# A change to a kernel

A Trainium2 kernel in raw Bass. Each change is traced through the code before it is run; then its result is given, and at the end why.

## The inputs

From the reference program:

~~~python
D_MODEL = 1024
BATCH = 1
SEQ = 256
DEPTH = 2
N_EVEN = (DEPTH + 1) // 2
N_ODD = DEPTH // 2
HEAD_DIM = 64
ATT_HEADS = 8
ATT_WIDTH = ATT_HEADS * HEAD_DIM
DILATED_BRANCHES = ((128, 1), (512, 4), (2048, 16))
ATT_QBLOCK = 64
ROPE_THETA = 10000.0
SGU_GROUPS = 8
SGU_DIM = 64
SGU_WIDTH = SGU_GROUPS * SGU_DIM
SGU_CHUNK = 128
IN_WIDTH = 3 * ATT_WIDTH + 2 * SGU_WIDTH
MIX_WIDTH = ATT_WIDTH + SGU_WIDTH
S5_GROUP = 16
S5_GROUPS = D_MODEL // S5_GROUP
S5_STATE = 64
PEER_HEADS = 8
PEER_QDIM = 256
PEER_HALF = PEER_QDIM // 2
PEER_NKEYS = 128
PEER_EXPERTS = PEER_NKEYS * PEER_NKEYS
PEER_TOPK = 16
PEER_TBLOCK = 128
RMS_EPS = 1e-6
LN_EPS = 1e-5
kernel_name = 'hybrid_dilated_sgu_s5_peer'
_drawn_inputs = setup_inputs
def setup_inputs(seed: int = 0) -> dict:
    key = jax.random.key(seed)
    ks = iter(jax.random.split(key, 32))
    def nrm(shape, scale):
        return scale * jax.random.normal(next(ks), shape, jnp.float32)
    n = jnp.arange(S5_STATE, dtype=jnp.float32)
    return {
        'x': nrm((BATCH, SEQ, D_MODEL), 1.0),
        'norm_mix_g': 1.0 + nrm((DEPTH, D_MODEL), 0.02),
        'norm_ffn_g': 1.0 + nrm((DEPTH, D_MODEL), 0.02),
        'final_norm_g': 1.0 + nrm((D_MODEL,), 0.02),
        'mix_w_in': nrm((N_EVEN, D_MODEL, IN_WIDTH), D_MODEL ** -0.5),
        'sgu_norm_g': 1.0 + nrm((N_EVEN, SGU_GROUPS, SGU_DIM), 0.02),
        'sgu_w': nrm((N_EVEN, SGU_GROUPS, SGU_CHUNK, SGU_CHUNK), SGU_CHUNK ** -0.5),
        'sgu_b': 1.0 + nrm((N_EVEN, SGU_GROUPS, SGU_CHUNK), 0.02),
        'mix_w_out': nrm((N_EVEN, MIX_WIDTH, D_MODEL), MIX_WIDTH ** -0.5),
        's5_lambda_re': -0.5 + nrm((N_ODD, S5_GROUPS, S5_STATE), 0.01),
        's5_lambda_im': math.pi * n + nrm((N_ODD, S5_GROUPS, S5_STATE), 0.01),
        's5_b_re': nrm((N_ODD, S5_GROUPS, S5_STATE, S5_GROUP), (2 * S5_GROUP) ** -0.5),
        's5_b_im': nrm((N_ODD, S5_GROUPS, S5_STATE, S5_GROUP), (2 * S5_GROUP) ** -0.5),
        's5_c_re': nrm((N_ODD, S5_GROUPS, S5_GROUP, S5_STATE), S5_STATE ** -0.5),
        's5_c_im': nrm((N_ODD, S5_GROUPS, S5_GROUP, S5_STATE), S5_STATE ** -0.5),
        's5_d': nrm((N_ODD, D_MODEL), 1.0),
        's5_log_step': jax.random.uniform(next(ks), (N_ODD, S5_GROUPS), jnp.float32,
                                          minval=math.log(1e-3), maxval=math.log(1e-1)),
        'glu_w': nrm((N_ODD, D_MODEL, D_MODEL), D_MODEL ** -0.5),
        'glu_b': nrm((N_ODD, D_MODEL), 0.01),
        'peer_wq': nrm((DEPTH, D_MODEL, PEER_HEADS * PEER_QDIM), D_MODEL ** -0.5),
        'peer_subkeys': nrm((DEPTH, 2, PEER_NKEYS, PEER_HALF), PEER_HALF ** -0.5),
        'peer_u': nrm((DEPTH, PEER_EXPERTS, D_MODEL), D_MODEL ** -0.5),
        'peer_v': nrm((DEPTH, PEER_EXPERTS, D_MODEL), PEER_HEADS ** -0.5),
    }
def setup_inputs(seed=0):
    import zlib
    import numpy as np
    out = dict(_drawn_inputs(seed))
    spreads = {}
    factors = {'final_norm_g': 27.582,
     'sgu_norm_g': 8.797,
     's5_lambda_re': 200.0,
     'glu_b': 32.29,
     'sgu_b': 2.926,
     's5_lambda_im': 31.84,
     's5_b_re': 38.728,
     's5_b_im': 38.32,
     's5_c_re': 41.056,
     's5_c_im': 39.984,
     's5_log_step': 36.016,
     'norm_ffn_g': 2.69}
    for name, (base, spread) in spreads.items():
        noise = np.random.default_rng([zlib.crc32(name.encode()), seed]).standard_normal(out[name].shape)
        drawn = base * np.exp(spread * noise) if base else spread * noise
        out[name] = __import__('jax').numpy.asarray(drawn.astype(out[name].dtype))
    for name, factor in factors.items():
        out[name] = (out[name] * factor).astype(out[name].dtype)
    return out
~~~

## The kernel

This version passes the check below. Parts that the changes do not touch are left out, as marked.

~~~python
import math
from contextlib import ExitStack
import concourse.bass as bass
from concourse import mybir
ALU = mybir.AluOpType
ACT = mybir.ActivationFunctionType
AX = mybir.AxisListType
F32 = mybir.dt.float32
U32 = mybir.dt.uint32
P = 128
SEQ = 256
D = 1024
T = SEQ // P
KC = D // P
HEADS, HD = 8, 64
AW = HEADS * HD
BANK = 512
# ... lines 18 to 26 stand in the diff
RMS_EPS, LN_EPS = 1e-6, 1e-5
SCALE = HD ** -0.5
LOWEST = -3.0e38
ROUND = 12582912.0
TWO_PI_HI = 6.28125
TWO_PI_LO = 2 * math.pi - 6.28125
# ... lines 33 to 41 stand in the diff
GLU_USE = [12, 18]
Q_USE = {(0, 0): 2, (0, 1): 3, (0, 2): 4, (0, 3): 7, (1, 3): 8, (1, 0): 9, (1, 1): 10, (1, 2): 11,
# ... lines 44 to 62 stand in the diff
        work[n + slot // TOPK].setdefault(slot % TOPK, []).extend(stages)
    def query(n, slot, phase, b):
        at(n, slot, ("q_mm", phase, b, 0, 3))
        at(n, slot + 1, ("q_mm", phase, b, 3, 6))
        at(n, slot + 2, ("q_mm", phase, b, 6, 8))
        at(n, slot + 3, ("q_in", phase, b))
        at(n, slot + 4, ("q_turn", phase, b))
        at(n, slot + 6, ("q_copy", phase, b))
# ... lines 71 to 82 stand in the diff
        at(n, slot + 2, (name, *which, 6, 8))
# ... lines 84 to 92 stand in the diff
    at(1, 3, ("sgu_norm", 1))
    at(1, 4, ("sgu_mm", 1))
    at(1, 5, ("sgu_gate", 1))
    attention(1, 6, 1)
# ... lines 97 to 104 stand in the diff
    at(3, 7, ("w_sum", 1, 1))
    norm(3, 8, 3)
    query(3, 14, 0, 3)
# ... lines 108 to 114 left out
    for t in range(T):
# ... lines 116 to 121 left out
        for c in range(KC):
            slot = 11 + 10 * c
# ... lines 124 to 143 left out
        for b in range(4):
            query(g, 103 + 6 * b, 2 + t, b)
    at(24, 2, ("y_sum", 6))
    norm(24, 3, 8)
    return work
WORK = between()
LAST = [("y_sum", 7), ("norm_sq", 9), ("norm_ms", 9), ("norm_sd", 9), ("norm_h", 9)]
C_ID, C_CNT, C_NEG, C_COS, C_SIN, C_NSIN, C_IOTA, C_TIME, C_HPI, C_ONE = 0, 128, 512, 896, 960, 1024, 1088, 1104, 1232, 1233
C_ALL = 1361
def trunk(nc, x_in, vecs, cols_in, cst_in, w_in, sgu_g, sgu_wT, sgu_bT, w_out, s5_par, s5_b, s5_c, glu_w, wq, skT, uv_tab,
          out):
    with ExitStack() as ctx:
        def sb(name, shape, dt=F32):
            return ctx.enter_context(nc.sbuf_tensor(name, shape, dt))
        def sem(name):
            return ctx.enter_context(nc.semaphore(name))
        x = sb("x", [P, T, D])
        h = sb("h", [P, T, D])
# ... lines 162 to 169 stand in the diff
        ncs, gsum, grec = ([tiny[:, 8 + 2 * i + e:9 + 2 * i + e] for e in range(2)] for i in range(3))
        sq_warm = tiny[:, 14:15]
        rings = sb("rings", [P, 8 * 2 * D])
        wst = sb("wst", [P, 2, KC, BANK])
        mem = sb("mem", [P, 9472])
        dgs = sb("dgs", [P, KC * BANK])
        scr = sb("scr", [P, 2048])
        sgw = sb("sgw", [P, D])
        ps = ctx.enter_context(nc.psum_tensor("ps", [P, 8, BANK], F32))
        def four(bank):
            return ps[:, bank, :].rearrange("p (a s) -> p a s", a=4)
# ... lines 181 to 183 left out
        cos_t = cst[:, C_COS:C_COS + 64].rearrange("p (t k) -> p t k", t=T)
        sin_t = cst[:, C_SIN:C_SIN + 64].rearrange("p (t k) -> p t k", t=T)
        nsin_t = cst[:, C_NSIN:C_NSIN + 64].rearrange("p (t k) -> p t k", t=T)
        iota16 = cst[:, C_IOTA:C_IOTA + 16]
# ... lines 188 to 195 stand in the diff
        def part(start, size, pattern="p (a s) -> p a s", **dims):
            ap = mem[:, start:start + size]
            return ap.rearrange(pattern, **dims) if dims else ap
        akT, aqT = part(0, 1024, a=4), part(1024, 1024, a=4)
        vv, zu, zg = (part(2048 + 1024 * i, 1024, a=T) for i in range(3))
        E = [part(5120 + BANK * i, BANK) for i in range(2)]
        PT = [part(6144 + BANK * i, BANK) for i in range(2)]
        sg_tmp, sg_gain = (part(7168 + BANK * i, BANK) for i in range(2))
        rot_a, rot_b = (part(8448 + BANK * i, BANK) for i in range(2))
# ... lines 205 to 215 stand in the diff
        top = sb("top", [P, 2, TOPK])
        top_i = sb("top_i", [P, 2, TOPK], U32)
        top_f = sb("top_f", [P, 2, TOPK])
# ... lines 219 to 241 left out
        ld_x = [sem(f"ld_x{t}") for t in range(T)]
        ld_id, ld_win0b, ld_cst, ld_sgu, ld_sk, ld_s5, ld_c, ld_b, st_out = (
            sem(n) for n in ("ld_id", "ld_win0b", "ld_cst", "ld_sgu", "ld_sk", "ld_s5", "ld_c", "ld_b", "st_out"))
        ld_win = [sem(f"ld_win{n}") for n in range(5)]
# ... lines 246 to 252 stand in the diff
         p_done, pT_done, pT_act, sp_done, o_done, mix_done, mT_done, mT_act, mT_dve) = (sem(n) for n in (
             "z_done", "z_dve", "z_act", "sgm_ok", "qkT_done", "qT_act", "kT_dve", "lnv_done", "lsd_done", "g_done",
             "sc_done", "nm_done", "ex_done", "p_done", "pT_done", "pT_act", "sp_done", "o_done", "mix_done",
             "mT_done", "mT_act", "mT_dve"))
        (qs_act, qt_done, qt_dve, s_done, s_act, idx_ok, cs_ok, exp_ok, share_ok, dot_ok, v_done, diag_ok) = (
            sem(n) for n in ("qs_act", "qt_done", "qt_dve", "s_done", "s_act", "idx_ok", "cs_ok", "exp_ok",
                             "share_ok", "dot_ok", "v_done", "diag_ok"))
        (dt_ok, th_ok, dec_ok, thr_ok, cs5_ok, n_ok, csn_ok, b_ok, bT_done, bT_act, whole_ok, frac_ok, tab_ok, xs_done,
         w_ok, d_ok, cz_zero, cz_ok, yc_done, g_ok, gT_done, sig_ok) = (
             sem(n) for n in (
# ... lines 263 to 268 left out
        def bc(ap, dims):
            at = dims.index(None)
            for _ in range(at):
                ap = ap.unsqueeze(1)
# ... lines 273 to 278 stand in the diff
            c = 2 * (b if p == 0 else (b + 1) % 4)
            return slice(c, c + 2)
        def z_evacs(zi, on_dve):
            return sum((n < 2) == on_dve for _, n in Z_ORDER[:zi])
        @block.sync
        def _(sp):
            def load_vec(v):
                if v:
                    sp.wait_ge(h_done, 2 * v)
                r = VEC_ROW[v]
                sp.dma_start(vec[:, :], vecs[r:r + 1, :].to_broadcast([P, D])).then_inc(ld_vec, 16)
            def load_row(t):
                sp.wait_ge(tab_ok, KC * (t + 1))
                sp.dma_start(glu_row, vecs[6:7, :]).then_inc(ld_row, 16)
# ... lines 293 to 296 left out
            def load_w(*which):
                for w in which:
                    if w >= 2:
                        last_use = w - 2 + (w - 2 >= SHARED_USE - 1)
                        sp.wait_ge(w_used, last_use + 1)
# ... lines 302 to 305 left out
            def load_win(n, k0=0, k1=KC):
                sem_ = ld_win0b if k0 else ld_win[n]
                sp.dma_start(win[n][:, k0:k1, :], w_v[:, k0:k1, n * BANK:(n + 1) * BANK]).then_inc(sem_, 16)
            sp.dma_start(x[:, 0, :], x_in[0:P, :]).then_inc(ld_x[0], 16)
            sp.dma_start(ident, cst_in[:, C_ID:C_ID + P]).then_inc(ld_id, 16)
            sp.dma_start(cols[:, :], cols_in).then_inc(ld_col, 16)
# ... lines 312 to 314 left out
            sp.dma_start(cst[:, P:], cst_in[:, P:]).then_inc(ld_cst, 16)
            sp.dma_start(x[:, 1, :], x_in[P:2 * P, :]).then_inc(ld_x[1], 16)
# ... lines 317 to 319 left out
            sp.dma_start(sgw[:, :], sgu_wT).then_inc(ld_sgu, 16)
            sp.dma_start(sg_gain, sgu_g.to_broadcast([P, AW])).then_inc(ld_sgu, 16)
            sp.dma_start(sgb[:, :], sgu_bT).then_inc(ld_sgu, 16)
            sp.dma_start(s5p[:, :], s5_par).then_inc(ld_s5, 16)
            load_w(0, 1)
            load_vec(0)
            sp.dma_start(sk[:, :, :, :], skT).then_inc(ld_sk, 16)
            load_w(2, 3, 4, 5, 6)
            sp.wait_ge(sp_done, T)
# ... lines 329 to 334 stand in the diff
            load_w(11, 12)
            load_row(0)
            load_w(13, 14, 15, 16, 17, 18)
# ... lines 338 to 341 left out
            for t in range(T):
                sp.wait_ge(h_done, 5 + t)
                sp.dma_start(out[t * P:(t + 1) * P, :], h[:, t, :]).then_inc(st_out, 16)
            sp.wait_ge(st_out, 16 * T)
        @block.gpsimd
        def _(pool):
# ... lines 348 to 351 left out
            for g in range(GROUPS * TOPK):
# ... lines 353 to 355 left out
                if g < RING and g % 2 == 0:
                    pool.wait_ge(z_done, 6 + g // 2)
                if g >= RING:
                    pool.wait_ge(v_done, g - RING + 1)
                nc.gpsimd.indirect_dma_start(
                    out=ring[g % RING], out_offset=None, in_=uv_tab,
                    in_offset=bass.IndirectOffsetOnAxis(ap=idx[n % 4][:, s:s + 1], axis=0)).then_inc(got[g % RING], 16)
        @block.scalar
        def _(act):
            A = nc.scalar
            def warm():
# ... lines 367 to 404 stand in the diff
            def s5_dec():
                act.wait_ge(th_ok, 1)
                A.activation(dec, lrdt, ACT.Exp).then_inc(dec_ok, 1)
            def qkT_copy(t):
                act.wait_ge(qkT_done, 2 * t + 1)
                A.activation(aqT[:, :, t * P:(t + 1) * P], four(2), ACT.Copy).then_inc(qT_act, 1)
            def att_exp(a):
                t, units = att_units(a)
                keys = P * (t + 1)
                for i, (h0, nh) in enumerate(units):
                    act.wait_ge(nm_done, 2 * a + i + 1)
                    for j in range(nh):
                        c = 8 * t + h0 + 2 * j
                        e = E[i][:, j * keys:(j + 1) * keys]
                        ins = A.activation(e, e, ACT.Exp, bias=negmax[:, c:c + 1])
                    ins.then_inc(ex_done, 1)
            def att_pT_copy(a):
                for i in range(2):
                    act.wait_ge(pT_done, 2 * a + i + 1)
                    A.activation(PT[i], ps[:, 2 + i, :], ACT.Copy).then_inc(pT_act, 1)
# ... lines 425 to 431 stand in the diff
                k = Q_ORDER.index((p, b))
                act.wait_ge(w_used, Q_USE[p, b] + 1)
# ... lines 434 to 440 stand in the diff
                cols = score_cols(p, b)
                if p > 0:
                    last = cols.stop if p == 1 else PH * (p - 1) + 2 * b + 2
                    act.wait_ge(idx_ok, last)
                A.activation(S[:, cols, :], ps[:, 3, :].rearrange("p (a s) -> p a s", a=2),
                             ACT.Copy).then_inc(s_act, 1)
            def s5_trig():
# ... lines 448 to 451 left out
                A.activation(cs_, ab, ACT.Sin, bias=half_pi, scale=-1.0).then_inc(cs5_ok, 1)
# ... lines 453 to 456 left out
                A.activation(cos_n, cos_n, ACT.Sin, bias=half_pi, scale=-TURN).then_inc(csn_ok, 1)
            def s5_bT_copy():
                for b in range(4):
                    act.wait_ge(bT_done, b + 1)
                    A.activation(bT[:, 4 * b:4 * b + 4, :], four(b), ACT.Copy).then_inc(bT_act, 1)
# ... lines 462 to 468 left out
            def s5_tables(t, c):
# ... lines 470 to 476 left out
                A.activation(tab[ci % 2][:, 0, :, :], tab[ci % 2][:, 0, :, :], ACT.Sin, bias=half_pi,
                             scale=-TURN).then_inc(tab_ok, 1)
# ... lines 479 to 487 left out
            def s5_cmat(t, c):
# ... lines 489 to 494 left out
                for g in range(2):
                    half = slice(64 * g, 64 * g + 64)
                    for v, (r, sign) in enumerate(((0, 1.0), (0, -1.0), (1, -1.0))):
                        A.activation(cmat[ci % 2][half, :, v, 16 * g:16 * g + 16], c_raw[half, r, 4 * c:4 * c + 4, :],
                                     ACT.Copy, scale=sign).then_inc(cz_ok, 1)
                A.activation(one_diag[:, :], ident, ACT.Copy, scale=d_skip[:, c:c + 1]).then_inc(dd_ok, 1)
            def s5_gelu(t, half):
                act.wait_ge(yc_done, KC * t + 4 * (half + 1))
                A.activation(hTs[t][:, 4 * half:4 * half + 4, :], four(4 + 2 * t + half),
                             ACT.Gelu_apprx_tanh).then_inc(g_ok, 1)
            def glu_sig(t, b):
                act.wait_ge(w_used, GLU_USE[t] + b + 1)
                A.activation(gate[:, b * BANK:(b + 1) * BANK], ps[:, 2 + b, :], ACT.Tanh, scale=0.5).then_inc(sig_ok, 1)
            def gate_exp(n):
# ... lines 509 to 511 left out
                A.activation(gexp[n % 2][:, :], cs[n % 2][:, :], ACT.Exp, bias=ncs[n % 2],
                             accum_out=gsum[n % 2]).then_inc(exp_ok, 1)
            def weights(g):
# ... lines 515 to 522 stand in the diff
                A.activation(gel[i][:, every], dots[i][:, every], ACT.Gelu_apprx_tanh)
                act.drain()
                for c in cols:
                    A.activation(wgt[i][:, c], gel[i][:, c], ACT.Copy, scale=share[i][:, c])
                act.drain()
# ... lines 528 to 534 stand in the diff
                for name, *args in stages:
                    if name in stage:
                        stage[name](*args)
# ... lines 538 to 548 left out
        def _(pe):
            PE = nc.tensor
            moved = {}
            def banks_2_3():
                for what in moved:
                    pe.wait_ge(*moved[what])
            def wait_hT(m):
                pe.wait_ge(hT_act, m + 1)
                pe.wait_ge(hT_dve, m + 1)
            def turn(bank, src, done):
                for a in range(4):
                    ins = PE.transpose(ps[:, bank, a * P:(a + 1) * P], src[:, a * P:(a + 1) * P], ident)
                ins.then_inc(done, 1)
            def product(bank, lhs, rhs, done, k0=0, k1=KC, halves=False):
                for k in range(k0, k1):
                    if halves and k == KC // 2:
                        pe.wait_ge(ld_win0b, 16)
                    ins = PE.matmul(ps[:, bank, :], lhs[:, k, :], rhs[:, k, :], start=(k == 0), stop=(k == KC - 1))
                if k1 == KC:
                    ins.then_inc(done, 1)
            def stream(bank, t, use, k0=0, k1=KC):
                w = block_of(use)
# ... lines 571 to 607 stand in the diff
                    pe.wait_ge(pT_act, 2)
                    banks_2_3()
                for w in range(2):
                    turn(2 + w, qk[w], qkT_done)
                moved["q"], moved["k"] = (qT_act, t + 1), (kT_dve, t + 1)
            def att_scores(a):
# ... lines 614 to 617 left out
                for i, (h0, nh) in enumerate(units):
                    for j in range(nh):
                        hd = h0 + 2 * j
                        r = slice(HD * (hd % 2), HD * (hd % 2) + HD)
                        ins = PE.matmul(ps[:, i, j * keys:(j + 1) * keys], aqT[r, hd // 2, t * P:(t + 1) * P],
                                        akT[r, hd // 2, 0:keys], start=True, stop=True)
                    ins.then_inc(sc_done, 1)
            def att_pT(a):
                banks_2_3()
                for i in range(2):
                    pe.wait_ge(p_done, 2 * a + i + 1)
                    turn(2 + i, E[i], pT_done)
# ... lines 630 to 635 stand in the diff
                        hd = h0 + 2 * j
                        for kt in range(t + 1):
                            blk = j * (t + 1) + kt
                            ins = PE.matmul(ps[:, 6, hd * HD:(hd + 1) * HD], PT[i][:, blk * P:(blk + 1) * P],
                                            vv[:, kt, hd * HD:(hd + 1) * HD], start=(kt == 0), stop=(kt == t))
                ins.then_inc(o_done, 1)
# ... lines 642 to 663 stand in the diff
                    wait_hT(Q_NORM[p])
                    banks_2_3()
                stream(2, p % T, Q_USE[p, b], k0, k1)
            def q_turn(p, b):
                k = Q_ORDER.index((p, b))
                banks_2_3()
                pe.wait_ge(qs_act, k + 1)
                turn(3, qs, qt_done)
                moved["qs"] = (qs_act, k + 1)
            def q_score(p, b):
# ... lines 674 to 676 left out
                for a in range(4):
                    ins = PE.matmul(ps[:, 3, a * P:(a + 1) * P], qT[:, a, :], sk[:, p // T, a % 2, :], start=True, stop=True)
                ins.then_inc(s_done, 1)
                moved["scores"] = (s_act, k + 1)
            def s5_bT():
                pe.wait_ge(b_ok, 1)
                banks_2_3()
                for b in range(4):
                    for a in range(4):
                        c, r = (4 * b + a) // 2, a % 2
                        ins = PE.transpose(ps[:, b, a * P:(a + 1) * P],
# ... lines 688 to 690 left out
            def s5_in(t, c):
# ... lines 692 to 698 left out
                for r in range(2):
                    for j in range(4):
                        rows = slice(32 * j, 32 * j + 32)
                        at = 2 * P * (c % 2) + P * r
                        ins = PE.matmul(ps[:, j, at:at + P], bT[rows, 2 * c + r, :], hTs[t][rows, c, :],
                                        start=True, stop=True)
                ins.then_inc(xs_done, 1)
            def s5_out(t, c):
# ... lines 707 to 710 left out
                bank, cols_ = 4 + 2 * t + c // 4, slice(P * (c % 4), P * (c % 4) + P)
# ... lines 712 to 714 left out
                for q, (z_, r, v) in enumerate(terms):
                    for j in range(4):
                        ins = PE.matmul(ps[32 * j:32 * j + 32, bank, cols_], m[:, j, v, :], z_[:, r, j, :],
                                        start=False, stop=(q == 3))
                ins.then_inc(yc_done, 1)
            def gate_T(t, b):
                pe.wait_ge(g_ok, 2 * t + b + 1)
                for a in range(4):
                    ins = PE.transpose(ps[:, b, a * P:(a + 1) * P], hTs[t][:, 4 * b + a, :], ident)
                ins.then_inc(gT_done, 1)
            def glu_mm(t, b, k0, k1):
                pe.wait_ge(g_ok, 2 * t + 1 + (k1 > 4))
# ... lines 727 to 733 left out
                for k in range(k0, k1):
                    ins = PE.matmul(ps[:, 2 + b, :], hTs[t][:, k, :], wst[:, w % 2, k, :], start=False, stop=(k == KC - 1))
                if k1 == KC:
# ... lines 737 to 744 stand in the diff
                    ins = PE.matmul(ps[64 * b:64 * b + 64, 4 + 2 * t + half, :], diag[rows, g % DIAGS, rows],
                                    ring[g % RING][rows, D + b * BANK:D + (b + 1) * BANK],
                                    start=(g % (PH * TOPK) == 0), stop=(g % (PH * TOPK) == PH * TOPK - 1))
                ins.then_inc(v_done, 1)
            stage = dict(norm_T=norm_T, z=z, qk_turn=qk_turn, att_scores=att_scores, att_pT=att_pT, att_o=att_o, sgu_mm=sgu_mm,
                         mix_T=mix_T, w_mm=w_mm, q_mm=q_mm, q_turn=q_turn, q_score=q_score, s5_bT=s5_bT, s5_in=s5_in,
# ... lines 751 to 764 left out
        def _(dve):
            V = nc.vector
            def norm_ms(m):
                t = NORM_T[m]
                dve.wait_ge(sq_done, m + 1)
                V.tensor_scalar(ms[:, t:t + 1], ss[:, t:t + 1], 1.0 / D, RMS_EPS, ALU.mult, ALU.add).then_inc(ms_done, 1)
            def norm_r(m):
                t = NORM_T[m]
# ... lines 773 to 800 stand in the diff
            def z_out(zi):
                t, w = Z_ORDER[zi]
# ... lines 803 to 809 stand in the diff
                V.tensor_tensor(b4[:, :, 0, :], z4[:, :, 1, :], bc(nsin_t[:, t, :], [HEADS, None]), ALU.mult)
                V.tensor_tensor(b4[:, :, 1, :], z4[:, :, 0, :], bc(sin_t[:, t, :], [HEADS, None]), ALU.mult)
# ... lines 812 to 814 left out
                V.tensor_tensor(qk[w], rot_a, rot_b, ALU.add).then_inc(z_dve, 1)
# ... lines 816 to 833 left out
            def qkT_copy(t):
                dve.wait_ge(qkT_done, 2 * t + 2)
                V.tensor_copy(akT[:, :, t * P:(t + 1) * P], four(3)).then_inc(kT_dve, 1)
            def att_max(a):
                t, units = att_units(a)
                for i, (h0, nh) in enumerate(units):
                    cols = slice(8 * t + h0, 8 * t + h0 + 2 * nh - 1, 2)
# ... lines 841 to 846 left out
            def att_den(a):
                t, units = att_units(a)
                for i, (h0, nh) in enumerate(units):
                    cols = slice(8 * t + h0, 8 * t + h0 + 2 * nh - 1, 2)
# ... lines 851 to 855 left out
            def sgu_var(t):
# ... lines 857 to 868 left out
            def sgu_norm(t):
# ... lines 870 to 877 left out
            def sgu_gate(t):
                dve.wait_ge(sp_done, t + 1)
                dve.wait_ge(z_act, 3 + 3 * t)
# ... lines 881 to 887 stand in the diff
                V.reciprocal(rden[:, 8 * t:8 * t + 8], den[:, 8 * t:8 * t + 8])
                dve.drain()
# ... lines 890 to 896 stand in the diff
                dve.wait_ge(w_used, WOUT_USE[t] + b + 1)
                residual(t, b, ps[:, 2 + b, :])
            def q_copy(p, b):
                k = Q_ORDER.index((p, b))
                dve.wait_ge(qt_done, k + 1)
                if k > 0:
                    dve.wait_ge(s_done, k)
                V.tensor_copy(qT, four(3)).then_inc(qt_dve, 1)
            def y_sum(r):
                phase = (2, 4, 6, 7).index(r)
                t = phase % T
                dve.wait_ge(v_done, TOPK * PH * (phase + 1))
                for b in range(2):
                    for half in range(2):
                        xs = x[64 * half:64 * half + 64, t, b * BANK:(b + 1) * BANK]
                        ins = V.tensor_tensor(xs, xs, ps[64 * b:64 * b + 64, 4 + 2 * t + half, :], ALU.add)
                    ins.then_inc(x_done, 1)
            def s5_n():
# ... lines 915 to 924 left out
            def s5_k():
# ... lines 926 to 948 left out
            def s5_scaled(r):
# ... lines 950 to 953 left out
                for g in range(2):
                    half = slice(64 * g, 64 * g + 64)
                    ins = V.tensor_tensor(bs[half, :, r, :, g, :],
# ... lines 957 to 971 left out
            def s5_rot(t, c):
                ci = KC * t + c
                if ci == KC:
                    dve.wait_ge(csn_ok, 1)
                    zr, zi = z_last[:, 0, :], z_last[:, 1, :]
# ... lines 977 to 1001 left out
            def s5_scan(t, c):
                dve.wait_ge(dt5_ok, KC * t + c + 1)
                for r in range(2):
                    w = by_cos[:, r, :, :].rearrange("p j s -> p (j s)")
                    ins = V.tensor_tensor_scan(w, decay.rearrange("p j s -> p (j s)"), w, 0.0, ALU.mult, ALU.add)
# ... lines 1007 to 1078 left out
            def dot_product(g):
                n, s, t = g // TOPK, g % TOPK, g // TOPK // PH % T
                u = ring[g % RING][:, 0:D]
                dve.wait_ge(got[g % RING], 16 * (g // RING + 1))
                V.tensor_tensor_reduce(out=u, in0=u, in1=h[:, t, :], scale=1.0, scalar=0.0, op0=ALU.mult, op1=ALU.add,
# ... lines 1084 to 1090 stand in the diff
                          route_gate=route_gate)
            def run(stages):
                for name, *args in stages:
# ... lines 1094 to 1131 left out
def kernel(x, norm_mix_g, norm_ffn_g, final_norm_g, mix_w_in, sgu_norm_g, sgu_w, sgu_b, mix_w_out, s5_lambda_re,
# ... lines 1133 to 1138 left out
    def states(v):
        v = a(v)
        v = v.reshape((32, 2, 64) + v.shape[2:])
        return v.transpose((1, 2, 0) + tuple(range(3, v.ndim))).reshape((P, 32) + v.shape[3:])
    log_step = np.broadcast_to(a(s5_log_step)[0][:, None], (64, 64))
    data = {
# ... lines 1145 to 1151 stand in the diff
        "sgu_wT": a(sgu_w)[0].transpose(2, 0, 1).reshape(P, 8 * P),
        "sgu_bT": a(sgu_b)[0].T,
        "w_out": a(mix_w_out)[0],
# ... lines 1155 to 1172 left out
~~~

## The check

Each version is built for the chip and then run in the instruction-level simulator with its race detector on. The run must end, and the outputs must be finite and agree with the reference within bounds. A version can fail by a data race, a semaphore race, a deadlock, NaN or inf, wrong values, a read of memory that it has not written, or a refusal by the build. The simulator fills memory that was never written with NaN and refuses most reads of bytes that still belong to an earlier tile.

## Change 1, to the kernel above

~~~diff
--- before.py
+++ after.py
@@ -18,9 +18,9 @@
 PH, NK, TOPK = 8, 128, 16
 EXPERTS = NK * NK
 GROUPS = 2 * T * PH
-RING = 9
+RING = 10
 PACE = 1
-DIAGS = 16
+DIAGS = 8
 ROUTE = {0: "route_keys", 2: "route_pairs", 4: "route_best", 6: "route_index", 8: "route_gate"}
 EXP_AT = 6
 S5_TILES = 32
@@ -33,9 +33,9 @@
 INV_TWO_PI = 1 / (2 * math.pi)
 TURN = 6.2831845
 PI_BELOW = 3.1415925
-NORM_T = [0, 1, 0, 1, 0, 0, 1, 1, 0, 1]
-MIX_NORMS = [0, 1, 4, 6]
-FFN_NORMS = [2, 3, 5, 7, 8, 9]
+NORM_T = [0, 0, 1, 1, 0, 0, 1, 1, 0, 1]
+MIX_NORMS = [0, 2, 4, 6]
+FFN_NORMS = [1, 3, 5, 7, 8, 9]
 FFN_VEC = [0, 0, 1, 1, 2, 2]
 VEC_ROW = [1, 3, 4]
 WOUT_USE = [0, 5]
@@ -44,19 +44,20 @@
          (2, 0): 14, (2, 1): 15, (2, 2): 16, (2, 3): 17, (3, 0): 20, (3, 1): 21, (3, 2): 22, (3, 3): 23}
 SHARED_USE = 8
 Q_ORDER = list(Q_USE)
-Q_NORM = [2, 3, 5, 7]
+Q_NORM = [1, 3, 5, 7]
 Z_ORDER = [(0, 0), (0, 1), (0, 2), (0, 4), (0, 3), (1, 0), (1, 1), (1, 2), (1, 4), (1, 3)]
-PRELUDE = [("norm_T", 0), ("hT_copy", 0), ("norm_sq", 0), ("norm_ms", 0), ("norm_sd", 0), ("norm_r", 0),
+PRELUDE = [("norm_T", 0, 0), ("norm_T", 0, 1), ("hT_copy", 0), ("norm_sq", 0), ("norm_ms", 0), ("norm_sd", 0), ("norm_r", 0),
            ("z", 0, 0, 8), ("z_out", 0), ("z", 1, 0, 8), ("z_out", 1), ("z", 2, 0, 8), ("z_out", 2),
            ("qk_turn", 0), ("qkT_copy", 0), ("att_scores", 0), ("att_max", 0), ("att_exp", 0), ("att_den", 0),
-           ("norm_sq", 1), ("norm_ms", 1), ("norm_sd", 1), ("norm_r", 1), ("z", 3, 0, 8), ("z_out", 3),
-           ("sgu_var", 0), ("sgu_sd", 0), ("sgu_norm", 0), ("z", 4, 0, 8), ("z_out", 4),
-           ("att_pT", 0), ("att_pT_copy", 0), ("att_o", 0), ("norm_T", 1), ("hT_copy", 1), ("sgu_mm", 0), ("sgu_gate", 0),
-           ("z", 5, 0, 3), ("mix", 0), ("mix_T", 0), ("mixT_copy", 0), ("z", 5, 3, 4),
-           ("warm",), ("w_mm", 0, 0, 0, 8), ("w_sum", 0, 0), ("w_mm", 0, 1, 0, 8), ("w_sum", 0, 1), ("z", 5, 4, 8),
-           ("norm_sq", 2), ("norm_ms", 2), ("norm_sd", 2), ("norm_h", 2), ("norm_T", 2), ("hT_copy", 2), ("z_out", 5),
-           ("z", 6, 0, 1), ("q_mm", 0, 0, 0, 8), ("q_in", 0, 0), ("z", 6, 1, 2), ("q_turn", 0, 0), ("q_copy", 0, 0),
-           ("z", 6, 2, 3), ("q_score", 0, 0), ("q_keep", 0, 0), ("z", 6, 3, 8)]
+           ("z", 3, 0, 8), ("z_out", 3), ("sgu_var", 0), ("att_pT", 0), ("att_pT_copy", 0), ("z", 4, 0, 4),
+           ("sgu_sd", 0), ("sgu_norm", 0), ("att_o", 0), ("mix", 0), ("sgu_mm", 0), ("mix_T", 0, 0), ("mixT_act", 0),
+           ("z", 4, 4, 8), ("z_out", 4), ("sgu_gate", 0), ("warm",), ("w_mm", 0, 0, 0, 4), ("mix_T", 0, 1), ("mixT_dve", 0),
+           ("w_mm", 0, 1, 0, 4), ("w_mm", 0, 0, 4, 8), ("w_sum", 0, 0), ("w_mm", 0, 1, 4, 6), ("norm_T", 1, 0),
+           ("w_mm", 0, 1, 6, 8), ("w_sum", 0, 1), ("norm_T", 1, 1), ("hT_copy", 1),
+           ("norm_sq", 1), ("norm_ms", 1), ("norm_sd", 1), ("norm_r", 1), ("norm_T", 2, 0), ("norm_T", 2, 1),
+           ("q_mm", 0, 0, 0, 8), ("hT_copy", 2), ("q_in", 0, 0), ("norm_h", 1), ("z", 5, 0, 1), ("q_turn", 0, 0),
+           ("q_copy", 0, 0), ("z", 5, 1, 2), ("q_score", 0, 0), ("q_keep", 0, 0),
+           ("norm_sq", 2), ("norm_ms", 2), ("norm_sd", 2), ("z", 5, 2, 8), ("z", 6, 0, 8)]
 def between():
     work = {n: {} for n in range(GROUPS)}
     def at(n, slot, *stages):
@@ -71,12 +72,16 @@
         at(n, slot + 7, ("q_score", phase, b))
         at(n, slot + 9, ("q_keep", phase, b))
     def norm(n, slot, m):
-        for i, name in enumerate(("norm_sq", "norm_ms", "norm_sd", "norm_h", "norm_T", "hT_copy")):
-            if m < 8 or i < 4:
-                at(n, slot + i, (name, m))
+        if m < 8:
+            at(n, slot, ("norm_T", m, 0), ("norm_T", m, 1))
+            at(n, slot + 2, ("hT_copy", m))
+        for i, name in enumerate(("norm_sq", "norm_ms", "norm_sd")):
+            at(n, slot + i, (name, m))
+        at(n, slot + 3, ("norm_r", m), ("norm_h", m))
     def mix_norm(n, slot, m):
-        for i, name in enumerate(("norm_sq", "norm_ms", "norm_sd", "norm_r", "norm_d", "norm_T", "hT_copy")):
-            at(n, slot + i, (name, m))
+        for i, names in enumerate((("norm_sq",), ("norm_ms",), ("norm_sd",), ("norm_r",), ("norm_d",), ("norm_T",), ("hT_copy",))):
+            for name in names:
+                at(n, slot + i, *([(name, m, 0), (name, m, 1)] if name == "norm_T" else [(name, m)]))
     def product(n, slot, name, *which):
         at(n, slot, (name, *which, 0, 3))
         at(n, slot + 1, (name, *which, 3, 6))
@@ -84,9 +89,12 @@
     def attention(n, slot, a):
         for i, name in enumerate(("att_scores", "att_max", "att_exp", "att_den", "att_pT", "att_pT_copy", "att_o")):
             at(n, slot + i, (name, a))
-    at(0, 0, ("z_out", 6), ("z", 7, 0, 8), ("z", 8, 0, 8), ("z", 9, 0, 8), ("z_out", 7), ("z_out", 8), ("z_out", 9))
-    at(0, 2, ("qk_turn", 1))
-    at(0, 3, ("qkT_copy", 1))
+    at(0, 0, ("norm_r", 2), ("z_out", 5), ("z", 7, 0, 8))
+    at(0, 1, ("z_out", 6), ("z", 8, 0, 8))
+    at(0, 2, ("z", 9, 0, 4), ("z_out", 7))
+    at(0, 3, ("z", 9, 4, 8), ("qk_turn", 1))
+    at(0, 4, ("z_out", 8))
+    at(0, 5, ("z_out", 9), ("qkT_copy", 1))
     query(0, 6, 0, 1)
     at(1, 1, ("sgu_var", 1))
     at(1, 2, ("sgu_sd", 1))
@@ -97,8 +105,8 @@
     query(1, 13, 0, 2)
     attention(2, 6, 2)
     at(2, 14, ("mix", 1))
-    at(2, 15, ("mix_T", 1))
-    at(3, 0, ("mixT_copy", 1))
+    at(2, 15, ("mix_T", 1, 0), ("mix_T", 1, 1))
+    at(3, 0, ("mixT_act", 1), ("mixT_dve", 1))
     product(3, 1, "w_mm", 1, 0)
     at(3, 4, ("w_sum", 1, 0))
     product(3, 4, "w_mm", 1, 1)
@@ -162,8 +170,9 @@
         hTs = [sb(f"hT{t}", [P, KC, P]) for t in range(T)]
         cst = sb("cst", [P, C_ALL])
         vec = sb("vec", [P, D])
+        dia = sb("dia", [P, DIAGS * P])
         one_diag = sb("one_diag", [P, P])
-        cols = sb("cols", [P, 3 * KC])
+        cols = sb("cols", [P, 5 * KC])
         sk = sb("sk", [P, 2, 2, NK])
         tiny = sb("tiny", [P, 16])
         ss, ms, sd, rstd = (tiny[:, T * i:T * (i + 1)] for i in range(4))
@@ -188,8 +197,8 @@
         time_row = cst[:, C_TIME:C_TIME + P]
         half_pi = cst[:, C_HPI:C_HPI + 1]
         one_row = cst[0:1, C_ONE:C_ONE + P]
-        mix_gain = [cols[:, KC * i:KC * (i + 1)] for i in (0, 0, 1, 1)]
-        d_skip = cols[:, 2 * KC:3 * KC]
+        norm_gain = [cols[:, KC * i:KC * (i + 1)] for i in (0, 1, 0, 1, 2, 3, 2, 3)]
+        d_skip = cols[:, 4 * KC:5 * KC]
         win = [rings[:, 4096 * i:4096 * (i + 1)] for i in range(3)] + [dgs[:, :], rings[:, 12288:16384]]
         win = [w.rearrange("p (k n) -> p k n", k=KC) for w in win]
         qk = [scr[:, 1024 + BANK * w:1536 + BANK * w] for w in range(2)]
@@ -205,11 +214,11 @@
         negmax, den, rden = (sb(n, [P, 16]) for n in ("negmax", "den", "rden"))
         mu, var, lsd, lrs = (sb(n, [P, 8]) for n in ("mu", "var", "lsd", "lrs"))
         sgb = sb("sgb", [P, 8])
-        ring = [rings[:, 2 * D * i:2 * D * (i + 1)] for i in range(8)] + [dgs[:, 2 * D:4 * D]]
+        ring = [rings[:, 2 * D * i:2 * D * (i + 1)] for i in range(8)] + [dgs[:, 2 * D * i:2 * D * (i + 1)] for i in range(2)]
         qs = part(8448, BANK)
         qT = part(8960, BANK, a=4)
         S = scr[:, :].rearrange("p (g k) -> p g k", g=PH)
-        diag = dgs[:, 0:DIAGS * P].rearrange("p (s t) -> p s t", s=DIAGS)
+        diag = dia[:, :].rearrange("p (s t) -> p s t", s=DIAGS)
         cand = sb("cand", [P, 512])
         cand_a, cand_b = cand[:, 0:256], cand[:, 256:512]
         key_b = cand_b.rearrange("p (a k) -> p a k", a=2)
@@ -246,7 +255,7 @@
         ld_w = [sem(f"ld_w{i}") for i in range(2)]
         ld_vec, ld_col, ld_row = sem("ld_vec"), sem("ld_col"), sem("ld_row")
         got = [sem(f"got{b}") for b in range(RING)]
-        r_ok, rd_ok, sn_done, dt5_ok, dd_ok = (sem(n) for n in ("r_ok", "rd_ok", "sn_done", "dt5_ok", "dd_ok"))
+        sg_done, r_ok, rd_ok, sn_done, dt5_ok, dd_ok = (sem(n) for n in ("sg_done", "r_ok", "rd_ok", "sn_done", "dt5_ok", "dd_ok"))
         sq_done, ms_done, sd_done, h_done, nT_done, hT_act, hT_dve, x_done, w_used = (sem(n) for n in (
             "sq_done", "ms_done", "sd_done", "h_done", "nT_done", "hT_act", "hT_dve", "x_done", "w_used"))
         (z_done, z_dve, z_act, sgm_ok, qkT_done, qT_act, kT_dve, lnv_done, lsd_done, g_done, sc_done, nm_done, ex_done,
@@ -273,6 +282,10 @@
             for _ in range(len(dims) - 1 - at):
                 ap = ap.unsqueeze(len(ap.shape))
             return ap.to_broadcast([ap.shape[0]] + [ap.shape[1 + at] if d is None else d for d in dims])
+        def norm_bank(m, b):
+            return b + (4 if m == 2 else 0)
+        def z_bank(zi):
+            return 4 + zi % 2 + (2 if zi >= 5 else 0)
         def block_of(use):
             return use - (use >= SHARED_USE)
         def score_cols(p, b):
@@ -329,6 +342,7 @@
             sp.dma_start(c_raw, s5_c).then_inc(ld_c, 16)
             load_w(7)
             sp.wait_ge(mix_done, T)
+            sp.wait_ge(sg_done, T)
             sp.dma_start(b_raw, s5_b).then_inc(ld_b, 16)
             load_w(8, 9, 10)
             load_vec(1)
@@ -367,38 +381,35 @@
                 A.activation(sq_warm, half_pi, ACT.Sqrt)
             def norm_sq(m):
                 t = NORM_T[m]
-                if m < 2:
+                if m in (0, 2):
                     act.wait_ge(ld_x[t], 16)
                 else:
-                    act.wait_ge(x_done, 2 * (m - 1))
+                    act.wait_ge(x_done, max(2 * (m - 1), 2))
                 A.activation(h[:, t, :], x[:, t, :], ACT.Square, accum_out=ss[:, t:t + 1]).then_inc(sq_done, 1)
             def norm_sd(m):
                 t = NORM_T[m]
                 act.wait_ge(ms_done, m + 1)
                 A.activation(sd[:, t:t + 1], ms[:, t:t + 1], ACT.Sqrt).then_inc(sd_done, 1)
             def norm_d(m):
-                act.wait_ge(r_ok, MIX_NORMS.index(m) + 1)
+                act.wait_ge(r_ok, m + 1)
                 if m == 6:
                     act.wait_ge(yc_done, KC)
                 A.activation(one_diag[:, :], ident, ACT.Copy, scale=rstd[:, NORM_T[m]:NORM_T[m] + 1]).then_inc(rd_ok, 1)
             def hT_copy(m):
                 act.wait_ge(nT_done, 2 * m + 1)
                 hT = hTs[NORM_T[m]]
-                if m in MIX_NORMS:
-                    act.wait_ge(ld_col, 16)
-                    g = mix_gain[MIX_NORMS.index(m)]
-                    for k in range(4):
-                        ins = A.activation(hT[:, k, :], ps[:, 0, k * P:(k + 1) * P], ACT.Copy, scale=g[:, k:k + 1])
-                    ins.then_inc(hT_act, 1)
-                else:
-                    A.activation(hT[:, 0:4, :], four(0), ACT.Copy).then_inc(hT_act, 1)
+                act.wait_ge(ld_col, 16)
+                for k in range(4):
+                    ins = A.activation(hT[:, k, :], ps[:, norm_bank(m, 0), k * P:(k + 1) * P], ACT.Copy,
+                                       scale=norm_gain[m][:, k:k + 1])
+                ins.then_inc(hT_act, 1)
             def z_out(zi):
                 t, n = Z_ORDER[zi]
                 if n >= 2:
                     act.wait_ge(z_done, zi + 1)
                     dst, fn = {2: (vv, ACT.Copy), 3: (zu, ACT.Gelu_apprx_tanh), 4: (zg, ACT.Gelu_apprx_tanh)}[n]
-                    act.wait_ge(r_ok, t + 1)
-                    A.activation(dst[:, t, :], ps[:, 4 + zi % 2, :], fn, scale=rstd[:, t:t + 1]).then_inc(z_act, 1)
+                    act.wait_ge(r_ok, 2 * t + 1)
+                    A.activation(dst[:, t, :], ps[:, z_bank(zi), :], fn, scale=rstd[:, t:t + 1]).then_inc(z_act, 1)
             def s5_dt():
                 act.wait_ge(ld_s5, 16)
                 A.activation(dt_, log_step, ACT.Exp).then_inc(dt_ok, 1)
@@ -425,7 +436,7 @@
             def sgu_sd(t):
                 act.wait_ge(lnv_done, t + 1)
                 A.activation(lsd[:, :], var[:, :], ACT.Sqrt).then_inc(lsd_done, 1)
-            def mixT_copy(t):
+            def mixT_act(t):
                 act.wait_ge(mT_done, 2 * t + 1)
                 A.activation(hTs[t][:, 0:4, :], four(0), ACT.Copy).then_inc(mT_act, 1)
             def q_in(p, b):
@@ -434,7 +445,8 @@
                 act.wait_ge(z_dve, 3 if k == 0 else 4)
                 if k > 0:
                     act.wait_ge(qt_done, k)
-                A.activation(qs, ps[:, 2, :], ACT.Copy).then_inc(qs_act, 1)
+                act.wait_ge(r_ok, Q_NORM[p] + 1)
+                A.activation(qs, ps[:, 2, :], ACT.Copy, scale=rstd[:, p % T:p % T + 1]).then_inc(qs_act, 1)
             def q_keep(p, b):
                 k = Q_ORDER.index((p, b))
                 act.wait_ge(s_done, k + 1)
@@ -515,8 +527,8 @@
                 n, i = g // TOPK, g // TOPK % 2
                 cols = [slice(s, s + 1) for s in range(g % TOPK, g % TOPK + PACE)]
                 every = slice(g % TOPK, g % TOPK + PACE)
-                if g == 0:
-                    act.wait_ge(z_done, len(Z_ORDER))
+                if g >= DIAGS:
+                    act.wait_ge(v_done, g - DIAGS + 1)
                 if g % TOPK == 0:
                     act.wait_ge(share_ok, n + 1)
                 act.wait_ge(dot_ok, g + PACE)
@@ -528,7 +540,7 @@
                 for k, c in enumerate(cols):
                     A.activation(diag[:, (g + k) % DIAGS, :], ident, ACT.Copy, scale=wgt[i][:, c]).then_inc(diag_ok, 1)
             stage = dict(warm=warm, norm_sq=norm_sq, norm_sd=norm_sd, hT_copy=hT_copy, z_out=z_out, s5_dt=s5_dt, s5_dec=s5_dec,
-                         s5_bT_copy=s5_bT_copy, qkT_copy=qkT_copy, att_exp=att_exp, att_pT_copy=att_pT_copy, sgu_sd=sgu_sd, mixT_copy=mixT_copy,
+                         s5_bT_copy=s5_bT_copy, qkT_copy=qkT_copy, att_exp=att_exp, att_pT_copy=att_pT_copy, sgu_sd=sgu_sd, mixT_act=mixT_act,
                          q_in=q_in, q_keep=q_keep, s5_trig=s5_trig, s5_turns=s5_turns, s5_tables=s5_tables,
                          s5_decay=s5_decay, s5_cmat=s5_cmat, s5_gelu=s5_gelu, glu_sig=glu_sig, norm_d=norm_d)
             def run(stages):
@@ -571,37 +583,34 @@
                 if k0 == 0:
                     pe.wait_ge(ld_w[w % 2], 16 * (w // 2 + 1))
                 product(bank, hTs[t], wst[:, w % 2, :, :], w_used, k0, k1)
-            def norm_T(m):
-                t = NORM_T[m]
+            def norm_T(m, b):
+                t, bank = NORM_T[m], norm_bank(m, b)
                 if m == 0:
                     pe.wait_ge(ld_id, 16)
-                if m == 1:
-                    pe.wait_ge(p_done, 2)
-                if m < 2:
+                if m in (0, 2):
                     pe.wait_ge(ld_x[t], 16)
                 elif m in MIX_NORMS:
                     pe.wait_ge(rd_ok, MIX_NORMS.index(m) - 1)
                 else:
-                    pe.wait_ge(h_done, FFN_NORMS.index(m) + 1)
-                for b in range(2):
-                    if m < 2:
-                        turn(b, x[:, t, b * BANK:(b + 1) * BANK], nT_done)
-                    elif m in MIX_NORMS:
-                        for a in range(4):
-                            ins = PE.matmul(ps[:, b, a * P:(a + 1) * P], x[:, t, b * BANK + a * P:b * BANK + (a + 1) * P],
-                                            one_diag[:, :], start=True, stop=True)
-                        ins.then_inc(nT_done, 1)
-                    else:
-                        turn(b, h[:, t, b * BANK:(b + 1) * BANK], nT_done)
+                    pe.wait_ge(x_done, 2 * max(m - 2, 0) + b + 1)
+                if m == 1:
+                    pe.wait_ge(*((mT_act, 1), (mT_dve, 1))[b])
+                if m in (4, 6):
+                    for a in range(4):
+                        ins = PE.matmul(ps[:, bank, a * P:(a + 1) * P], x[:, t, b * BANK + a * P:b * BANK + (a + 1) * P],
+                                        one_diag[:, :], start=True, stop=True)
+                    ins.then_inc(nT_done, 1)
+                else:
+                    turn(bank, x[:, t, b * BANK:(b + 1) * BANK], nT_done)
             def z(zi, k0, k1):
                 t, n = Z_ORDER[zi]
                 if k0 == 0:
-                    wait_hT(t)
+                    wait_hT(2 * t)
                     pe.wait_ge(ld_win[n], 16)
-                if k0 == 0 and zi >= 2:
+                if k0 == 0 and zi >= 2 and zi not in (5, 6):
                     on_dve = Z_ORDER[zi - 2][1] < 2
                     pe.wait_ge(z_dve if on_dve else z_act, z_evacs(zi - 1, on_dve))
-                product(4 + zi % 2, hTs[t], win[n], z_done, k0, k1, halves=(n == 0))
+                product(z_bank(zi), hTs[t], win[n], z_done, k0, k1, halves=(n == 0))
             def qk_turn(t):
                 pe.wait_ge(z_dve, 2 * (t + 1))
                 if t == 1:
@@ -630,6 +639,8 @@
                 moved["pT"] = (pT_act, 2 * a + 2)
             def att_o(a):
                 t, units = att_units(a)
+                if a == 1:
+                    pe.wait_ge(z_act, z_evacs(len(Z_ORDER), False))
                 for i, (h0, nh) in enumerate(units):
                     pe.wait_ge(pT_act, 2 * a + i + 1)
                     for j in range(nh):
@@ -642,22 +653,22 @@
             def sgu_mm(t):
                 pe.wait_ge(sgm_ok, 1)
                 pe.wait_ge(g_done, t + 1)
+                if t == 1:
+                    pe.wait_ge(z_act, z_evacs(len(Z_ORDER), False))
                 for g in range(8):
                     cols = slice(g * 64, (g + 1) * 64)
                     ins = PE.matmul(ps[:, 7, cols], sgw[:, g * P:(g + 1) * P], zg[:, t, cols],
                                     start=True, stop=True)
                 ins.then_inc(sp_done, 1)
-            def mix_T(t):
-                pe.wait_ge(mix_done, t + 1)
-                if t == 0:
-                    wait_hT(1)
-                for b in range(2):
-                    turn(b, h[:, t, b * BANK:(b + 1) * BANK], mT_done)
+            def mix_T(t, b):
+                pe.wait_ge(*((mix_done, t + 1), (sg_done, t + 1))[b])
+                turn(b, h[:, t, b * BANK:(b + 1) * BANK], mT_done)
             def w_mm(t, b, k0, k1):
                 if k0 == 0:
                     pe.wait_ge(mT_act, t + 1)
+                    banks_2_3()
+                if k1 > 4:
                     pe.wait_ge(mT_dve, t + 1)
-                    banks_2_3()
                 stream(2 + b, t, WOUT_USE[t] + b, k0, k1)
             def q_mm(p, b, k0, k1):
                 if k0 == 0:
@@ -737,8 +748,6 @@
                     ins.then_inc(w_used, 1)
             def expert(g):
                 n, t = g // TOPK, g // TOPK // PH % T
-                if g == 0:
-                    pe.wait_ge(z_act, z_evacs(len(Z_ORDER), False))
                 pe.wait_ge(diag_ok, g + 1)
                 for half, b in ((0, 0), (1, 1), (0, 1), (1, 0)):
                     rows = slice(64 * half, 64 * half + 64)
@@ -773,28 +782,21 @@
                 dve.wait_ge(sd_done, m + 1)
                 V.reciprocal(rstd[:, t:t + 1], sd[:, t:t + 1]).then_inc(r_ok, 1)
                 dve.drain()
-                if m < 2:
+                if m in (0, 2):
                     dve.wait_ge(ld_cst, 16)
                     for w in (cos_t, sin_t, nsin_t):
                         V.tensor_scalar(w[:, t, :], w[:, t, :], rstd[:, t:t + 1], None, ALU.mult)
                     dve.drain()
             def norm_h(m):
                 t = NORM_T[m]
-                dve.wait_ge(sd_done, m + 1)
-                V.reciprocal(rstd[:, t:t + 1], sd[:, t:t + 1])
-                dve.drain()
                 dve.wait_ge(ld_vec, 16 * (FFN_VEC[FFN_NORMS.index(m)] + 1))
                 V.scalar_tensor_tensor(h[:, t, :], x[:, t, :], rstd[:, t:t + 1], vec[:, :], ALU.mult,
                                        ALU.mult).then_inc(h_done, 1)
             def hT_copy(m):
                 dve.wait_ge(nT_done, 2 * m + 2)
                 hT = hTs[NORM_T[m]][:, 4:8, :]
-                if m in MIX_NORMS:
-                    dve.wait_ge(ld_col, 16)
-                    V.tensor_tensor(hT, four(1), bc(mix_gain[MIX_NORMS.index(m)][:, 4:8], [None, P]),
-                                    ALU.mult).then_inc(hT_dve, 1)
-                else:
-                    V.tensor_copy(hT, four(1)).then_inc(hT_dve, 1)
+                dve.wait_ge(ld_col, 16)
+                V.tensor_tensor(hT, four(norm_bank(m, 1)), bc(norm_gain[m][:, 4:8], [None, P]), ALU.mult).then_inc(hT_dve, 1)
             def residual(t, b, term):
                 xs = x[:, t, b * BANK:(b + 1) * BANK]
                 V.tensor_tensor(xs, xs, term, ALU.add).then_inc(x_done, 1)
@@ -803,7 +805,7 @@
                 if w >= 2:
                     return
                 dve.wait_ge(z_done, zi + 1)
-                z4 = ps[:, 4 + zi % 2, :].rearrange("p (h a d) -> p h a d", h=HEADS, a=2)
+                z4 = ps[:, z_bank(zi), :].rearrange("p (h a d) -> p h a d", h=HEADS, a=2)
                 a4 = rot_a.rearrange("p (h a d) -> p h a d", h=HEADS, a=2)
                 b4 = rot_b.rearrange("p (h a d) -> p h a d", h=HEADS, a=2)
                 V.tensor_tensor(a4, z4, bc(cos_t[:, t, :], [HEADS, 2, None]), ALU.mult)
@@ -881,7 +883,7 @@
                 s3 = sg_tmp.rearrange("p (g d) -> p g d", g=8)
                 V.tensor_tensor(s3, ps[:, 7, :].rearrange("p (g d) -> p g d", g=8), bc(sgb[:, :], [None, 64]), ALU.add)
                 dve.drain()
-                V.tensor_tensor(h[:, t, AW:2 * AW], sg_tmp, zu[:, t, :], ALU.mult)
+                V.tensor_tensor(h[:, t, AW:2 * AW], sg_tmp, zu[:, t, :], ALU.mult).then_inc(sg_done, 1)
                 dve.drain()
             def mix(t):
                 dve.wait_ge(o_done, (1, 3)[t])
@@ -890,7 +892,7 @@
                 V.tensor_tensor(h[:, t, 0:AW].rearrange("p (h d) -> p h d", h=HEADS),
                                 ps[:, 6, :].rearrange("p (h d) -> p h d", h=HEADS),
                                 bc(rden[:, 8 * t:8 * t + 8], [None, HD]), ALU.mult).then_inc(mix_done, 1)
-            def mixT_copy(t):
+            def mixT_dve(t):
                 dve.wait_ge(mT_done, 2 * t + 2)
                 V.tensor_copy(hTs[t][:, 4:8, :], four(1)).then_inc(mT_dve, 1)
             def w_sum(t, b):
@@ -1084,7 +1086,7 @@
                                        accum_out=dots[n % 2][:, s:s + 1]).then_inc(dot_ok, 1)
             stage = dict(norm_ms=norm_ms, norm_h=norm_h, hT_copy=hT_copy, z_out=z_out, s5_th=s5_th, qkT_copy=qkT_copy,
                          att_max=att_max, att_den=att_den, sgu_var=sgu_var, sgu_norm=sgu_norm, sgu_gate=sgu_gate, mix=mix,
-                         mixT_copy=mixT_copy, w_sum=w_sum, q_copy=q_copy, y_sum=y_sum, s5_n=s5_n, s5_k=s5_k,
+                         mixT_dve=mixT_dve, w_sum=w_sum, q_copy=q_copy, y_sum=y_sum, s5_n=s5_n, s5_k=s5_k,
                          s5_b0=s5_b0, s5_b1=s5_b1, s5_rot=s5_rot,
                          s5_frac=s5_frac, s5_add=s5_add, s5_scan=s5_scan, s5_back=s5_back, glu_sum=glu_sum, norm_r=norm_r)
             router = dict(route_keys=route_keys, route_pairs=route_pairs, route_best=route_best, route_index=route_index,
@@ -1145,7 +1147,8 @@
         "x": a(x).reshape(SEQ, D),
         "vecs": np.stack([a(norm_mix_g)[0], a(norm_ffn_g)[0], a(norm_mix_g)[1], a(norm_ffn_g)[1], a(final_norm_g),
                           a(s5_d)[0], a(glu_b)[0]]),
-        "cols": np.concatenate([a(v)[i].reshape(KC, P).T for v, i in ((norm_mix_g, 0), (norm_mix_g, 1), (s5_d, 0))], axis=1),
+        "cols": np.concatenate([a(v)[i].reshape(KC, P).T for v, i in ((norm_mix_g, 0), (norm_ffn_g, 0), (norm_mix_g, 1),
+                                                                       (norm_ffn_g, 1), (s5_d, 0))], axis=1),
         "cst": constants(),
         "w_in": a(mix_w_in)[0],
         "sgu_g": a(sgu_norm_g)[0].reshape(1, AW),
~~~

### Trace

1. Hunks in order.
 - RING 9→10, DIAGS 16→8, `dia` [P,1024] new; ring slots 8 and 9 are both halves of `dgs`.
 - Norm order: NORM_T, MIX_NORMS, FFN_NORMS, Q_NORM. Norm 1 is now FFN of tile 0, norm 2 the mix norm of tile 1.
 - PRELUDE and `between` reordered; `norm_T(m,b)`, `mix_T(t,b)`, `mixT_act`/`mixT_dve`.
 - `cols` 3*KC→5*KC, `norm_gain`, `d_skip` at 4*KC.
 - Semaphore `sg_done`; SP waits on it before `b_raw`.
 - `norm_bank`: m=2 uses banks 4, 5. `z_bank`: zi≥5 uses 6, 7.
 - ACT: `norm_sq`, `norm_d`, `hT_copy`, `z_out`, `q_in` scaled by rstd, `weights` waits on v_done.
 - PE: `norm_T`, `z`, `att_o`, `sgu_mm`, `w_mm`, `expert`.
 - DVE: `norm_r`, `norm_h`, `hT_copy`, `sgu_gate`.
 - Host `cols` data.

2. Space. `dia` adds 8*128*4 = 4096 B, `cols` adds 64 B. Named totals in bytes: x 8192, h 8192, hT 8192, cst 5444, vec 4096, dia 4096, one_diag 512, cols 160, sk 2048, rings 65536, wst 32768, mem 37888, dgs 16384, scr 8192, sgw 4096. The sum is 205796. The usable space is about 208 KiB, leaving about 7,000. Further: tiny 64, negmax/den/rden 192, four [P,8] 128, sgb 32, top trio 384, cand 2048, leaving about 4,200. Lines 219 to 241 hold further allocations (idx, cs, gexp, wgt, dots, share, gel: [P,16] or so each, some doubled or quadrupled). A dozen to thirty such tiles take 1 to 2 KiB. The total cannot be closed because those lines are left out.

3. Host columns: mix0, ffn0, mix1, ffn1, s5_d. `norm_gain` indices (0,1,0,1,2,3,2,3) for m = 0..7: m=0 mix0, 1 ffn0, 2 mix0, 3 ffn0, 4 mix1, 5 ffn1, 6 mix1, 7 ffn1. These match NORM_T and the role lists. d_skip at 4*KC is s5_d.

4. Does `s5_cmat` or a norm still agree on scale? For m=4,6 the matmul with `one_diag` scaled by rstd applies rstd; for FFN the transpose is raw x and `q_in` multiplies by rstd. The query token is the partition at bank 2 (lhs is hT), so the scale is per token and correct. In `q_in`, `r_ok >= Q_NORM[p]+1`: p=0 gives 2, p=1 gives 4, p=2 gives 6, p=3 gives 8. Every norm 0..7 now runs norm_r, so r_ok counts m+1. Norm 8 and 9: `norm_h` needs rstd. `norm()` adds norm_r for m=8. LAST, however, has ("norm_sq", 9), ("norm_ms", 9), ("norm_sd", 9), ("norm_h", 9), unchanged, with no norm_r.

5. Does norm 9 get rstd? `norm_h` formerly held `dve.wait_ge(sd_done, m + 1)`, `V.reciprocal(rstd...)` and the drain, all removed. The base prints `WORK = between()` followed by `LAST = [("y_sum", 7), ("norm_sq", 9), ("norm_ms", 9), ("norm_sd", 9), ("norm_h", 9)]`, and no hunk touches it. The hunk that begins at 97 ends before it and the next starts at 162. So norm_h(9) on DVE uses `rstd[:, 1:2]` left by norm 7 (t=1), unless a left-out line in DVE handles LAST. The diff is complete, and the left-out DVE lines are unchanged by it, so a norm_r(9) there would have been in the passing version too. There norm_r(9) would only be a duplicate, which is implausible.

6. Is the stale rstd wrong in value? norm 7 is computed on x tile 1 after the GLU layer, before PEER of layer 1. Norm 9 is on x after PEER. y_sum(7) adds the expert output with peer_v scale PEER_HEADS**-0.5 and norm_ffn_g scaled by 2.69, so x changes materially. The final gain is 27.582. The row norm therefore differs and the final output of tile 1 is scaled by the wrong factor, finite.

7. Does it also produce a race? norm_h(9) overwrites `h[:, 1, :]`, and `norm_sq(9)` writes `A.activation(h[:, t, :], x[:, t, :], ACT.Square, ...)` on ACT. Formerly norm_h's wait on sd_done ordered DVE after ACT's Square. Now norm_h(9) waits only on `ld_vec`. But in the DVE run, `norm_ms(9)` precedes it and has `dve.wait_ge(sq_done, m + 1)`, i.e. 10. So the Square's write to h is complete before norm_h writes h. rstd is read by DVE and was written by DVE in norm_r(7) with a drain, so that access is ordered. `ms` is written by DVE and read by ACT for sd; norm_h does not touch it. No race arises from this. x reads by both are reads.

8. Other norms' h ordering. norm 1 in PRELUDE: norm_sq 1 on ACT waits x_done ≥ max(0,2)=2, then writes h[:,0]. Does PE's mix_T(0) reading h[:,0] finish? x_done 2 follows w_used, whose w_mm waits mT_act, so it does. norm_sq 2 writes h[:,1] after ld_x[1], and nobody else has used it. norm_h(1) comes after norm_ms(1). Norm_sq 3 waits x_done 4: good.

9. norm_T order. m=1 b=0 waits x_done ≥1 and mT_act ≥1 for bank 0; b=1 waits x_done 2 and mT_dve for bank 1. m=3: x_done ≥ 3+b. m=5, 7: 7+b and 11+b. Norm 5 is tile 0 after GLU of t=0. x_done increments, interleaved: w_sum 4, then y_sum phase 0 gives 6, GLU of t=0 8, y_sum phase 1 10, GLU of t=1 12. The old norm_sq uses 2*(m-1): m=4→6 (y_sum phase 0), m=5→8. So m=5's transpose waits 7 and 8, and m=7's 11 and 12, ending at the same 2*(m-1). Consistent.

10. hTs overwrite: hT_copy(1) writes hTs[0] after nT_done; w_mm(0) readers precede norm_T(1,1) on PE, and the half-0 copy waits nT_done 3, incremented by norm_T(1,0), which comes before `("w_mm", 0, 1, 6, 8)`. That w_mm reads k=6,7, i.e. hTs[0][:, 6:8], while the ACT copy writes 0:4. The DVE half waits nT_done 4, after it. Matmuls complete in program order, so both halves are safe.

11. Banks: norm_T(2) uses 4 and 5, whose z 3 and 4 are evacuated by ACT z_out 3 and 4. norm_T(2,·) has no z_act wait, but norm_T(1) waits mT_act, which ACT issues from mixT_act before z_out 4. z_out(4) precedes sgu_gate, which waits `z_act, 3`; sg_done then gates mix_T(0,1), earlier on PE. That closes it. z 5 and 6 use banks 6 and 7: mix (bank 6) completed before mix_T(0,0), sgu_gate's bank 7 before mix_T(0,1). z 7 (bank 7) waits the z 5 evacuation by z_dve. z 4 reads `win[3]`, in dgs; ring 8 loads wait z_done 6+4=10, all z products.

12. diag: `weights` waits v_done g-7 for the slot g-8. Closed by count. att_o(1) and sgu_mm(1) wait z_act for all ACT evacuations; expert 0 writes banks 4/5, last read by hT_copy(2), which all z's of tile 1 wait on by `wait_hT(2)`.

13. Weighing. The certain fault is norm 9: LAST lacks a norm_r while norm_h no longer forms rstd. The second half of the output is normalised with norm 7's value. It is finite and ordered, so the forecast is wrong values; the remaining risk is the unsummed SBUF allocation, or a left-out end section that runs norm_r.

Verdict before the run: it gives wrong values (chance of passing: 6 in 100).

### Result

The version deadlocked.

~~~text
DeadlockException: Deadlock detected!
simulate(): machine quiescent with 21 timeline(s) still parked — deadlock:
  Core 0: DVE waits for PE, PE waits for ACT, ACT waits for DVE.
  Core 0: DVE is stuck at I-10808 (TensorCopy, kernel.py:906): qt_done (Sem169) is 0 and must be >= 1. PE I-6811 (Matmult, kernel.py:572) would add 1, but comes 3 instructions after I-6808, where PE is stuck; 15 more instructions would add to it.
  Core 0: PE is st
~~~

## Trying a fix

DVE's message line is `q_copy(0, 0)`: `qt_done` is 0, needs 1. The adder, PE I-6811, is the last of `turn`'s four transposes in `q_turn`. PE stands at the first, I-6808, so likely at `qs_act` 1; its line is cut. ACT's `q_in(0, 0)` waits for `z_dve` 3. The prelude's `z_out` 0 and 1 give 2. The change moved `z_out(5)`, the third, to `at(0, 0, ...)`, behind `q_copy(0, 0)` on DVE: a cycle. The wait guards `qs`, which shares `mem` with `rot_a`; only two earlier writers now exist, so 2 suffices. `z_out(5)` waits for `z_done` 6, after `q_score` on PE. `k > 0` still needs 4. Separately, step 5's missing `norm_r` 9 in `LAST` stands and is mended too.

~~~diff
--- before.py
+++ after.py
@@ -156,5 +156,5 @@
     return work
 WORK = between()
-LAST = [("y_sum", 7), ("norm_sq", 9), ("norm_ms", 9), ("norm_sd", 9), ("norm_h", 9)]
+LAST = [("y_sum", 7), ("norm_sq", 9), ("norm_ms", 9), ("norm_sd", 9), ("norm_r", 9), ("norm_h", 9)]
 C_ID, C_CNT, C_NEG, C_COS, C_SIN, C_NSIN, C_IOTA, C_TIME, C_HPI, C_ONE = 0, 128, 512, 896, 960, 1024, 1088, 1104, 1232, 1233
 C_ALL = 1361
@@ -443,5 +443,5 @@
                 k = Q_ORDER.index((p, b))
                 act.wait_ge(w_used, Q_USE[p, b] + 1)
-                act.wait_ge(z_dve, 3 if k == 0 else 4)
+                act.wait_ge(z_dve, 2 if k == 0 else 4)
                 if k > 0:
                     act.wait_ge(qt_done, k)
~~~

A count of 2 is reached before `q_in(0, 0)`, so `qs_act`, `qt_done` and then `z_out(5)` follow. Its rotation buffers are free by then: `q_copy` has waited for the turn, and `z_done` 6 follows `q_score` on PE. `norm_r` 9 supplies a fresh `rstd`, and no space is added. The remaining risk is a later race or cycle among the moved norms, the new banks or the eight diagonals, where waits are partly left out. Chance of passing: 79 in 100.

The patched version passed the check.

The run confirms that the two edits together complete with outputs in bounds; the patched version was not run on a chip. No run tested either edit alone, so the effect of the `LAST` edit rests on code. The count cures the hang and adds no order; the change keeps its schedule. Moving `("z_out", 5)` back before `("q_in", 0, 0)` would also need the rest of z 5 moved forward and would give up part of the new order.

## Why change 1 failed

A wait for a fixed count can pass only if enough increments come before it without passing through the waiter. In `q_in` the 3 was context left from the old PRELUDE, where `("z_out", 5)` preceded `("q_in", 0, 0)` and supplied the third increment. A chip would hang too: these are real semaphore waits on in-order queues.

The second fault's rule is that whoever reads `rstd` needs a stage that forms it for that norm. Before the change `norm_h` formed it itself; now only `norm_r` does, so `LAST` needs one.

The trace in hindsight. Step 4 missed the fault: it checked `r_ok` in `q_in`, rightly, but passed over the neighbouring context line `act.wait_ge(z_dve, 3 if k == 0 else 4)`. No step walked the three engine queues through PRELUDE. Step 11 named the wait of z 7 for the evacuation of z 5 but not the wait of `q_in(0, 0)` that counts the same evacuation. Read in order, its banks for z 5 and 6 are swapped: `z_bank(5)` is 7 and `z_bank(6)` is 6; its closure covers both. Step 8 named only `mT_act`, which covers `mix_T(0, 0)`; the read of `h` by `mix_T(0, 1)` is covered by the `mT_dve` wait that `w_mm` makes when `k1 > 4`, so its conclusion holds. Step 2's allowance of 1 to 2 KiB for unprinted tiles was a guess, though the patched version, with the same allocations, built.

The norm 9 fault of steps 5 and 6 stands in the printed code but lies later than the deadlock, so its effect was not run; the patched version removes it. Step 13 took it for the failure that the run would show and left no room for a deadlock; that forecast was false.

To carry over. When a change moves a stage in an in-order schedule, list each engine's stages up to every wait with a fixed count on that stage's semaphore, and check that enough increments precede it without passing through the waiter. Do this also for waits that the diff leaves as context.
